# A change to a kernel

A Trainium2 kernel in Tile for eight cores. Each change is traced through the code before it is run; then its result is given, and at the end why.

## The inputs

From the reference program:

~~~python
D_MODEL = 1024
BATCH = 1
SEQ = 4096
DEPTH = 1
CHUNK = 64
N_LEFT_CHUNKS = 8
BAND = (N_LEFT_CHUNKS + 1) * CHUNK
MIX_WIDTH = D_MODEL
ATTN_WIDTH = MIX_WIDTH // 2
HEAD_DIM = 64
N_HEADS = ATTN_WIDTH // HEAD_DIM
REL_CLIP = 256
POOL_WIDTH = MIX_WIDTH - ATTN_WIDTH
POOL_WINDOWS = (2, 4, 8, 16)
N_POOL_GROUPS = len(POOL_WINDOWS)
POOL_GROUP = POOL_WIDTH // N_POOL_GROUPS
IN_WIDTH = 3 * ATTN_WIDTH + POOL_WIDTH + MIX_WIDTH
EPS = 1e-6
NEG_INF = -1e30
kernel_name = "hybrid_chunk_attn_pool_block"
_drawn_inputs = setup_float32
def setup_float32(seed: int = 0) -> dict:
    key = jax.random.key(0)
    ks = jax.random.split(key, 12)
    f32 = jnp.float32
    x = jax.random.normal(ks[0], (BATCH, SEQ, D_MODEL), f32)
    c = jax.random.normal(ks[1], (BATCH, D_MODEL), f32)
    norm_g = 1.0 + 0.02 * jax.random.normal(ks[2], (DEPTH, D_MODEL), f32)
    w_ada = 0.5 * D_MODEL ** -0.5 * jax.random.normal(ks[3], (DEPTH, D_MODEL, 3 * D_MODEL), f32)
    b_ada = 0.02 * jax.random.normal(ks[4], (DEPTH, 3 * D_MODEL), f32)
    w_in = D_MODEL ** -0.5 * jax.random.normal(ks[5], (DEPTH, D_MODEL, IN_WIDTH), f32)
    q_norm_g = 1.0 + 0.02 * jax.random.normal(ks[6], (DEPTH, HEAD_DIM), f32)
    k_norm_g = 1.0 + 0.02 * jax.random.normal(ks[7], (DEPTH, HEAD_DIM), f32)
    rel_bias = 0.5 * jax.random.normal(ks[8], (DEPTH, N_HEADS, 2 * REL_CLIP + 1), f32)
    w_pool = POOL_GROUP ** -0.5 * jax.random.normal(ks[9], (DEPTH, N_POOL_GROUPS, POOL_GROUP, POOL_GROUP), f32)
    pool_scale = 1.0 + 0.02 * jax.random.normal(ks[10], (DEPTH, POOL_WIDTH), f32)
    w_out = MIX_WIDTH ** -0.5 * jax.random.normal(ks[11], (DEPTH, MIX_WIDTH, D_MODEL), f32)
    return {"x": x, "c": c, "norm_g": norm_g, "w_ada": w_ada, "b_ada": b_ada,
            "w_in": w_in, "q_norm_g": q_norm_g, "k_norm_g": k_norm_g,
            "rel_bias": rel_bias, "w_pool": w_pool, "pool_scale": pool_scale,
            "w_out": w_out}
def setup_float32(seed=0):
    import zlib
    import numpy as np
    out = dict(_drawn_inputs(seed))
    spreads = {}
    factors = {'norm_g': 7.117,
     'b_ada': 3.612,
     'q_norm_g': 8.0,
     'k_norm_g': 8.0,
     'rel_bias': 6.399,
     'pool_scale': 8.0}
    for name, (base, spread) in spreads.items():
        noise = np.random.default_rng([zlib.crc32(name.encode()), seed]).standard_normal(out[name].shape)
        drawn = base * np.exp(spread * noise) if base else spread * noise
        out[name] = __import__('jax').numpy.asarray(drawn.astype(out[name].dtype))
    for name, factor in factors.items():
        out[name] = (out[name] * factor).astype(out[name].dtype)
    return out
def setup_inputs():
    return {k: jnp.asarray(v).astype(jnp.bfloat16) for k, v in setup_float32(0).items()}
~~~

## The kernel

This version passes the check below.

~~~python
import ml_dtypes
import numpy as np
import concourse.bass as bass
from concourse import mybir
from concourse.libnrt import (
    PhysicalAddress,
    get_dma_mask_from_physical,
    logical_to_physical_core_id,
)
from concourse.masks import make_identity
BF = mybir.dt.bfloat16
F32 = mybir.dt.float32
ACT = mybir.ActivationFunctionType
ALU = mybir.AluOpType
AX = mybir.AxisListType
POOL = mybir.EngineType.Pool
SP = mybir.EngineType.SP
N_ARMS = 512
WINDOWS = (2, 4, 8, 16)
EPS = 1e-6
MASKED = -1e30
def input_shard_spec():
    every = ("core_a", "core_b", "hbm")
    return {
        "x": (None, every, None),
        "w_ada": (None, None, every),
        "b_ada": (None, every),
    }
def _band_tables():
    s = np.arange(128)[:, None]
    t = np.arange(128)[None, :]
    t16 = np.arange(16)[None, :]
    body = np.zeros((128, 4, 128), np.float32)
    first = np.zeros((128, 4, 128), np.float32)
    prev = np.zeros((128, 4, 16), np.float32)
    for g, w in enumerate(WINDOWS):
        inside = (s <= t) & (s > t - w)
        body[:, g] = inside / w - (s == t)
        first[:, g] = inside / np.minimum(t + 1, w) - (s == t)
        prev[:, g] = ((s - 128) > (t16 - w)) / w
    flat = lambda a: a.reshape(128, -1)
    ordinary = np.concatenate([flat(body), flat(prev), np.zeros((128, 2))], axis=1)
    rank0 = np.concatenate(
        [flat(first), flat(prev) * 0, np.full((128, 2), MASKED)], axis=1
    )
    per_rank = np.stack([rank0] + [ordinary] * 7)
    return per_rank.astype(ml_dtypes.bfloat16), ordinary.astype(ml_dtypes.bfloat16)
def _targets(arm):
    rank = arm.logical % 8
    base = arm.logical - rank
    phys = [
        logical_to_physical_core_id(base + r, arm.node_id_4 & 1, trn_type="TRN2")
        for r in range(8)
    ]
    return rank, phys
def _engines(phys, src, dst):
    return get_dma_mask_from_physical(phys[src], phys[dst])
def kernel(tc, ins, outs):
    nc = tc.nc
    out = outs[0]
    x, w_in, w_out = ins["x"], ins["w_in"], ins["w_out"]
    per_rank_np, ordinary_np = _band_tables()
    per_rank_tab = nc.inline_tensor(per_rank_np, name="band_first")
    ordinary_tab = nc.inline_tensor(ordinary_np, name="band_rest")
    gate_dram = nc.dram_tensor("gate_row", [8, 128], F32)
    ext_dram = nc.dram_tensor("bias_ext", [8, 768], BF)
    recv = [nc.dram_tensor(f"recv{i}", [8, 128, 1024], BF) for i in range(4)]
    arm_phys = [logical_to_physical_core_id(r, 0, trn_type="TRN2") for r in range(8)]
    into0 = sum(bin(_engines(arm_phys, r, 0)).count("1") for r in range(1, 8))
    from contextlib import ExitStack
    with ExitStack() as es:
        cst = es.enter_context(tc.tile_pool(name="cst", bufs=1))
        big = es.enter_context(tc.tile_pool(name="big", bufs=1))
        wk = es.enter_context(tc.tile_pool(name="wk", bufs=2))
        sm = es.enter_context(tc.tile_pool(name="sm", bufs=4))
        att = es.enter_context(tc.tile_pool(name="att", bufs=3))
        ps = es.enter_context(tc.psum_pool(name="ps", bufs=1))
        def bank(b, shape=(128, 512), dt=F32):
            return ps.tile(list(shape), dt, name=f"bank{b}", offset=2048 * b)
        TR, PV = 4, 5
        fil_turn = [0]
        def filt():
            fil_turn[0] ^= 1
            return bank(6 + fil_turn[0])
        ident = cst.tile([128, 128], BF, name="ident")
        ident_f = cst.tile([24, 24], F32, name="ident_f")
        flip = cst.tile([128, 128], BF, name="flip")
        warm = cst.tile([128, 512], BF, name="warm")
        c_rows = cst.tile([8, 128], BF, name="c_rows")
        g_rows = cst.tile([8, 128], BF, name="g_rows")
        stage = cst.tile([8, 128], BF, name="stage")
        cz = cst.tile([128, 8, 9], BF, name="cz")
        gcol = cst.tile([128, 8], F32, name="gcol")
        flag = cst.tile([128, 1], F32, name="flag")
        cols = cst.tile([128, 8], F32, name="cols")
        wada = cst.tile([128, 8, 384], BF, name="wada")
        bada = cst.tile([3, 128], BF, name="bada")
        modrow = cst.tile([3, 128], F32, name="modrow")
        every = cst.tile([24, 128], F32, name="every")
        eps_t = cst.tile([128, 1], F32, name="eps_t")
        modc = cst.tile([128, 16], F32, name="modc")
        G = cst.tile([128, 8], F32, name="G")
        qg = cst.tile([128, 1], F32, name="qg")
        gate_b = cst.tile([128, 1024], F32, name="gate_b")
        bandF = cst.tile([128, 578], BF, name="bandF")
        bandR = cst.tile([128, 578], BF, name="bandR")
        ext = cst.tile([8, 768], BF, name="ext")
        rb = cst.tile([8, 513], BF, name="rb")
        wpool = cst.tile([128, 4, 128], BF, name="wpool")
        xt = big.tile([128, 4, 1024], BF, name="xt")
        hT = big.tile([128, 8, 512], BF, name="hT")
        win = big.tile([128, 8, 3072], BF, name="win")
        wout = big.tile([128, 8, 1024], BF, name="wout")
        kvo = big.tile([128, 2, 4, 512], BF, name="kvo")
        kvh = big.tile([128, 2, 4, 512], BF, name="kvh")
        qz = big.tile([128, 4, 2, 512], BF, name="qz")
        szT = big.tile([128, 8, 512], BF, name="szT")
        u = big.tile([128, 4, 512], BF, name="u")
        uh = big.tile([128, 512], BF, name="uh")
        yT = big.tile([128, 8, 512], BF, name="yT")
        bias = big.tile([128, 8, 640], BF, name="bias")
        kTo, vo = kvo[:, 0], kvo[:, 1]
        kTh, vh = kvh[:, 0], kvh[:, 1]
        es.enter_context(tc.manual_schedule())
        nc.scalar.dma_start(out=c_rows[:], in_=ins["c"][0].rearrange("(a p) -> a p", p=128))
        nc.scalar.dma_start(out=bada[:], in_=ins["b_ada"][0].rearrange("(a p) -> a p", p=128))
        nc.scalar.dma_start(out=g_rows[:], in_=ins["norm_g"][0].rearrange("(a p) -> a p", p=128))
        nc.scalar.dma_start(out=rb[:], in_=ins["rel_bias"][0])
        for half in range(2):
            nc.sync.dma_start(out=wada[:, half * 4:half * 4 + 4, :], in_=ins["w_ada"][0, half * 512:half * 512 + 512].rearrange("(k p) c -> p k c", p=128))
        for i in range(4):
            nc.sync.dma_start(out=xt[:, i, :], in_=x[0, i * 128:(i + 1) * 128, :])
        def load_win(c0, k, n, w=512):
            nc.sync.dma_start(
                out=win[:, k:k + n, c0:c0 + w],
                in_=w_in[0, k * 128:(k + n) * 128, c0:c0 + w].rearrange("(k p) c -> p k c", p=128),
            )
        load_win(512, 0, 2)
        nc.vector.memset(warm[:], 0.0)
        nc.vector.memset(eps_t[:], EPS)
        nc.vector.memset(cz[:], 0.0)
        nc.vector.memset(uh[:], 0.0)
        warm_act = sm.tile([128, 1], F32, name="ss")
        nc.scalar.activation(out=warm_act[:], in_=eps_t[:], func=ACT.Sqrt)
        make_identity(nc, ident[:])
        nc.gpsimd.memset(ident_f[:], 0.0)
        make_identity(nc, ident_f[:], nomemset=True)
        shared = [every[:], kvh[:], uh[:]] + [r[:, :, :] for r in recv]
        cc = es.enter_context(
            tc.collective(replica_groups=[list(range(8))], shared_outs=shared, sems=10)
        )
        s_mod, s_kv, s_u = cc.sems[0], cc.sems[1], cc.sems[2]
        s_out = cc.sems[3:10]
        nc.gpsimd.memset(qz[64:128, :, 0, :], 0.0)
        nc.gpsimd.memset(qz[0:64, :, 1, :], 0.0)
        def spin(n):
            w = bank(7)
            for _ in range(n):
                nc.tensor.matmul(w[:], lhsT=warm[:, 0:128], rhs=warm[:], start=True, stop=True)
        spin(6)
        pc = bank(4, (128, 1024), BF)
        nc.tensor.transpose(pc[:, 0:8], c_rows[:], ident[0:8, 0:8])
        for j in range(3):
            nc.vector.tensor_copy(out=cz[:, :, 4 * j], in_=pc[:, 0:8])
        spin(2)
        pm = bank(5)
        for k in range(8):
            for j in range(3):
                nc.tensor.matmul(pm[0:3, 0:128], lhsT=cz[:, k, 3 * j:3 * j + 3], rhs=wada[:, k, j * 128:(j + 1) * 128], start=k == 0 and j == 0, stop=k == 7 and j == 2)
        def rms_stats(i, eng):
            ss = sm.tile([128, 1], F32, name="ss2")
            junk = wk.tile([128, 1024], BF, name="junk", tag="jk")
            if eng == "act":
                nc.scalar.activation(out=junk[:], in_=xt[:, i, :], func=ACT.Square, accum_out=ss[:])
            else:
                nc.vector.tensor_tensor_reduce(out=junk[:], in0=xt[:, i, :], in1=xt[:, i, :], scale=1.0, scalar=0.0, op0=ALU.mult, op1=ALU.add, accum_out=ss[:])
            return ss
        def rms_root(ss):
            sd = sm.tile([128, 1], F32, name="sd")
            nc.scalar.activation(out=sd[:], in_=ss[:], func=ACT.Sqrt, scale=1.0 / 1024, bias=eps_t[:])
            return sd
        def rms_apply(i, sd):
            rs = sm.tile([128, 1], F32, name="rs")
            nc.vector.reciprocal(out=rs[:], in_=sd[:])
            xi = wk.tile([128, 1024], BF, name="xn", tag="xo", bufs=4)
            nc.vector.tensor_scalar(out=xi[:], in0=xt[:, i, :], scalar1=rs[:], scalar2=None, op0=ALU.mult)
            return xi
        xT = [bank(b, (128, 2, 512), BF) for b in range(4)]
        def rms_turn(i, xi):
            for k in range(8):
                nc.tensor.transpose(xT[k // 2][:, k % 2, i * 128:(i + 1) * 128], xi[:, k * 128:(k + 1) * 128], ident[:])
        sd0 = rms_root(rms_stats(0, "act"))
        nc.vector.tensor_tensor(out=modrow[:], in0=pm[0:3, 0:128], in1=bada[:], op=ALU.add)
        nc.vector.memset(win[0:1, 2, 512:513], 0.0)
        inc = cc.remote_dma_broadcast_einops(every[:], modrow[:], remote_sem=s_mod, repeat="R p f -> S (R p) f")
        load_win(512, 2, 2)
        load_win(512, 4, 2)
        load_win(512, 6, 2)
        pg = bank(4, (128, 1024), BF)
        nc.tensor.transpose(pg[:, 0:8], g_rows[:], ident[0:8, 0:8])
        ss1 = rms_stats(1, "dve")
        ss2 = rms_stats(2, "act")
        sd1 = rms_root(ss1)
        sd2 = rms_root(ss2)
        spin(2)
        rms_turn(0, rms_apply(0, sd0))
        rms_turn(1, rms_apply(1, sd1))
        nc.vector.tensor_copy(out=gcol[:], in_=pg[:, 0:8])
        sd3 = rms_root(rms_stats(3, "act"))
        rms_turn(2, rms_apply(2, sd2))
        xi = rms_apply(3, sd3)
        cc.wait_inc(s_mod, inc, acquire=[every[:]])
        pmc = bank(5)
        nc.tensor.transpose(pmc[:, 0:24], every[:], ident_f[:])
        nc.vector.scalar_tensor_tensor(out=G[:], in0=pmc[:, 8:16], scalar=1.0, in1=gcol[:], op0=ALU.add, op1=ALU.mult)
        nc.vector.tensor_copy(out=modc[:], in_=pmc[:, 0:16])
        rms_turn(3, xi)
        for k in range(8):
            src = xT[k // 2][:, k % 2, :]
            if k in (2, 3, 6, 7):
                nc.scalar.activation(out=hT[:, k, :], in_=src, func=ACT.Identity, scale=G[:, k:k + 1], bias=modc[:, k:k + 1])
            else:
                nc.vector.tensor_scalar(out=hT[:, k, :], in0=src, scalar1=G[:, k:k + 1], scalar2=modc[:, k:k + 1], op0=ALU.mult, op1=ALU.add)
        nc.sync.dma_start(out=gate_dram[:, :], in_=every[16:24, :])
        for k in range(0, 8, 4):
            load_win(1024, k, 4)
        nc.sync.dma_start(out=stage[0:4, :], in_=ins["pool_scale"][0].rearrange("(a p) -> a p", p=128))
        for row, name in ((4, "q_norm_g"), (5, "k_norm_g")):
            for half in range(2):
                nc.sync.dma_start(out=stage[row:row + 1, half * 64:(half + 1) * 64], in_=ins[name][:, :])
        nc.gpsimd.memset(flip[:], 0.0)
        nc.gpsimd.affine_select(out=flip[:], in_=flip[:], compare_op=ALU.not_equal, fill=1.0, base=-127, pattern=[[1, 128]], channel_multiplier=1)
        nc.gpsimd.tensor_copy(out=ext[:, 0:383], in_=rb[:, 0:1].to_broadcast([8, 383]))
        nc.gpsimd.tensor_copy(out=ext[:, 383:767], in_=rb[:, 0:384])
        nc.gpsimd.memset(ext[:, 767:768], 0.0)
        nc.sync.dma_start(out=ext_dram[:, :], in_=ext[:])
        for k in range(0, 8, 4):
            load_win(0, k, 4)
        pid = nc.sync.partition_id()
        nc.sync.dma_start(out=bandF[:], in_=per_rank_tab[bass.ds(pid, 1), :, :].rearrange("a p c -> (a p) c"))
        nc.sync.dma_start(out=bias[:], in_=bass.AP(ext_dram, 0, [[1, 128], [768, 8], [1, 640]]))
        for k in range(0, 8, 4):
            load_win(1536, k, 4)
        nc.sync.dma_start(out=gate_b[:], in_=bass.AP(gate_dram, 0, [[0, 128], [1, 1024]]))
        for k in range(0, 8, 4):
            load_win(2048, k, 4)
        def rows_to_cols(b, n, reverse, ms=range(4)):
            if not reverse:
                tp = bank(b, (128, 1024), BF)
                for m in ms:
                    nc.tensor.transpose(tp[:, m * 128:(m + 1) * 128], n[:, m * 128:(m + 1) * 128], ident[:])
                return tp
            tp = bank(b)
            for m in ms:
                nc.tensor.matmul(tp[:, m * 128:(m + 1) * 128], lhsT=n[:, m * 128:(m + 1) * 128], rhs=flip[:], start=True, stop=True)
            return tp
        def proj_rows(ps, i, c0, ks=range(8)):
            for k in ks:
                nc.tensor.matmul(ps, lhsT=hT[:, k, i * 128:(i + 1) * 128], rhs=win[:, k, c0:c0 + 512], start=k == 0, stop=k == 7)
        def norm_square(ps):
            sq = wk.tile([128, 512], F32, name="sq", tag="jk")
            nc.scalar.activation(out=sq[:], in_=ps, func=ACT.Square)
            return sq
        def norm_stats(sq):
            ss = sm.tile([128, 8], F32, name="hss")
            nc.vector.tensor_reduce(out=ss[:], in_=sq[:].rearrange("p (h d) -> p h d", d=64), axis=AX.X, op=ALU.add)
            sd = sm.tile([128, 8], F32, name="hsd")
            nc.scalar.activation(out=sd[:], in_=ss[:], func=ACT.Sqrt, scale=1.0 / 64, bias=eps_t[:])
            return sd
        def norm_apply(ps, sd):
            rs = sm.tile([128, 8], F32, name="hrs")
            nc.vector.reciprocal(out=rs[:], in_=sd[:])
            n = wk.tile([128, 512], BF, name="hn")
            nc.vector.tensor_tensor(
                out=n[:].rearrange("p (h d) -> p h d", d=64),
                in0=ps.rearrange("p (h d) -> p h d", d=64),
                in1=rs[:].unsqueeze(2).to_broadcast([128, 8, 64]),
                op=ALU.mult,
            )
            return n
        kp = [bank(4 + i) for i in range(4)]
        for k in range(8):
            for i in range(4):
                nc.tensor.matmul(kp[i][:], lhsT=hT[:, k, i * 128:(i + 1) * 128], rhs=win[:, k, 512:1024], start=k == 0, stop=k == 7)
        def k_out(i, n):
            tp = rows_to_cols(4 + i, n, False)
            nc.vector.tensor_copy(out=kTo[:, :, i * 128:(i + 1) * 128], in_=tp[:, 0:512].rearrange("p (m t) -> p m t", m=4))
        def do_v(i):
            vp = bank(i)
            proj_rows(vp[:], i, 1024)
            nc.scalar.copy(out=vo[:, i, :], in_=vp[:])
        sd0 = norm_stats(norm_square(kp[0][:]))
        sq1 = norm_square(kp[1][:])
        do_sq2 = lambda: norm_square(kp[2][:])
        sd1 = norm_stats(sq1)
        n0 = norm_apply(kp[0][:], sd0)
        sd2 = norm_stats(do_sq2())
        n1 = norm_apply(kp[1][:], sd1)
        sd3 = norm_stats(norm_square(kp[3][:]))
        do_v(0)
        do_v(1)
        n2 = norm_apply(kp[2][:], sd2)
        k_out(0, n0)
        n3 = norm_apply(kp[3][:], sd3)
        do_v(2)
        k_out(1, n1)
        do_v(3)
        k_out(2, n2)
        k_out(3, n3)
        nc.vector.memset(wout[0:1, 0, 0:1], 0.0)
        def send_next(srcs, dst, sem):
            for arm in tc.SwitchCoreId([POOL], n=N_ARMS):
                rank, phys = _targets(arm)
                to, frm = (rank + 1) % 8, (rank - 1) % 8
                pa = PhysicalAddress.from_phys(phys[to])
                cc.remote_dma_fused([bass.RemoteDMATransfer(
                    dma_engine_mask=_engines(phys, rank, to), srcs=[srcs],
                    dsts=[bass.Dst(dst, rid=arm.pa.rid, pnc=pa.pnc, write_sem=sem.sem)])])
                cc.wait_inc(sem, bin(_engines(phys, frm, rank)).count("1"), acquire=[dst])
        nc.gpsimd.tensor_copy(out=flag[:], in_=bandF[:, 576:577])
        nc.gpsimd.memset(bias[64:128, :, 576:640], MASKED)
        nc.gpsimd.memset(bias[0:64, :, 0:64], MASKED)
        nc.gpsimd.tensor_scalar(out=bias[:, :, 0:128], in0=bias[:, :, 0:128], scalar1=flag[:], scalar2=None, op0=ALU.add)
        nc.gpsimd.tensor_scalar(out=gate_b[:], in0=gate_b[:], scalar1=0.5, scalar2=None, op0=ALU.mult)
        send_next(kvo[:], kvh[:], s_kv)
        nc.sync.dma_start(out=wout[:], in_=w_out[0].rearrange("(k p) c -> p k c", p=128))
        for k in range(0, 8, 4):
            load_win(2560, k, 4)
        nc.sync.dma_start(out=bandR[:], in_=ordinary_tab[:, :])
        nc.sync.dma_start(out=wpool[:], in_=ins["w_pool"][0].rearrange("g i o -> i g o"))
        pcol = bank(3, (128, 1024), BF)
        nc.tensor.transpose(pcol[:, 0:6], stage[0:6, :], ident[0:6, 0:6])
        nc.vector.tensor_copy(out=cols[:, 0:6], in_=pcol[:, 0:6])
        nc.vector.scalar_tensor_tensor(out=qg[:], in0=cols[:, 4:5], scalar=0.125, in1=cols[:, 5:6], op0=ALU.mult, op1=ALU.mult)
        def q_out(i, n):
            tp = rows_to_cols(7 - i, n, True)
            for hh in range(2):
                ps64 = slice(hh * 64, (hh + 1) * 64)
                dst = qz[ps64, :, hh, i * 128:(i + 1) * 128]
                src = tp[ps64, 0:512].rearrange("p (m t) -> p m t", m=4)
                if hh == 0:
                    nc.vector.tensor_scalar(out=dst, in0=src, scalar1=qg[ps64, :], scalar2=None, op0=ALU.mult)
                else:
                    nc.scalar.activation(out=dst, in_=src, func=ACT.Copy, scale=qg[ps64, :])
        qp = {i: bank(7 - i) for i in (3, 2, 1, 0)}
        qs = lambda i: norm_stats(norm_square(qp[i][:]))
        proj_rows(qp[3][:], 3, 0)
        sd3 = qs(3)
        proj_rows(qp[2][:], 2, 0)
        n3 = norm_apply(qp[3][:], sd3)
        sd2 = qs(2)
        q_out(3, n3)
        proj_rows(qp[1][:], 1, 0)
        n2 = norm_apply(qp[2][:], sd2)
        sd1 = qs(1)
        q_out(2, n2)
        proj_rows(qp[0][:], 0, 0)
        n1 = norm_apply(qp[1][:], sd1)
        sd0 = qs(0)
        order = [(i, h) for i in (3, 2, 1, 0) for h in range(8)]
        negm, rsum, pvs, pts, ps_ = {}, {}, {}, {}, {}
        def scores(n):
            i, h = order[n]
            m, hh = divmod(h, 2)
            sps = bank(2 * (n % 2), (128, 1024))
            tok = slice(i * 128, (i + 1) * 128)
            if h == 0:
                negm[i] = sm.tile([128, 8], F32, name="negm")
                rsum[i] = sm.tile([128, 8], F32, name="rsum")
            nh = (4 - i) * 128
            nc.tensor.matmul(sps[:, 512 - nh:512], lhsT=qz[:, m, hh, tok], rhs=kTh[:, m, i * 128:512], start=True, stop=True)
            nc.tensor.matmul(sps[:, 512:512 + (i + 1) * 128], lhsT=qz[:, m, hh, tok], rhs=kTo[:, m, 0:(i + 1) * 128], start=True, stop=True)
            sp = att.tile([128, 640], F32, name="sp")
            nc.vector.tensor_tensor_reduce(
                out=sp[:], in0=sps[:, i * 128:i * 128 + 640], in1=bias[:, h, :], scale=-1.0, scalar=3.0e38,
                op0=ALU.add, op1=ALU.min, accum_out=negm[i][:, h:h + 1])
            if i > 0:
                t = 4 - i
                blk = bias[:, h, t * 128:(t + 1) * 128]
                nc.gpsimd.tensor_scalar(out=blk, in0=blk, scalar1=flag[:], scalar2=None, op0=ALU.add)
            p = att.tile([128, 640], BF, name="p")
            nc.scalar.activation(out=p[:], in_=sp[:], func=ACT.Exp, scale=-1.0, bias=negm[i][:, h:h + 1], accum_out=rsum[i][:, h:h + 1])
            ps_[n] = p
        def turn(n):
            p = ps_.pop(n)
            tp = bank(TR, (128, 1024), BF)
            for t in range(5):
                nc.tensor.transpose(tp[:, t * 128:(t + 1) * 128], p[:, t * 128:(t + 1) * 128], ident[:])
            pt = att.tile([128, 640], BF, name="pt")
            if n % 2 == 1:
                nc.scalar.copy(out=pt[:], in_=tp[:, 0:640])
            else:
                nc.vector.tensor_copy(out=pt[:], in_=tp[:, 0:640])
            pts[n] = pt
        def values(n):
            i, h = order[n]
            if h == 0:
                pvs[i] = bank(PV)
            pt = pts.pop(n)
            for t in range(5):
                w = i + t
                v = vh[:, w, h * 64:(h + 1) * 64] if w < 4 else vo[:, w - 4, h * 64:(h + 1) * 64]
                nc.tensor.matmul(pvs[i][:, h * 64:(h + 1) * 64], lhsT=pt[:, t * 128:(t + 1) * 128], rhs=v, start=t == 0, stop=t == 4)
        a_tiles = {}
        def normalise(i, h0, h1):
            if h0 == 0:
                a_tiles[i] = wk.tile([128, 512], BF, name="a")
            rinv = sm.tile([128, 8], F32, name="rinv")
            nc.vector.reciprocal(out=rinv[:, h0:h1], in_=rsum[i][:, h0:h1])
            nc.vector.tensor_tensor(
                out=a_tiles[i][:, h0 * 64:h1 * 64].rearrange("p (h d) -> p h d", d=64),
                in0=pvs[i][:, h0 * 64:h1 * 64].rearrange("p (h d) -> p h d", d=64),
                in1=rinv[:, h0:h1].unsqueeze(2).to_broadcast([128, h1 - h0, 64]), op=ALU.mult)
        def gated(i, m0, m1):
            tok = slice(i * 128, (i + 1) * 128)
            tp = rows_to_cols(TR, a_tiles[i], True, range(m0, m1))
            nc.vector.tensor_tensor(
                out=yT[:, m0:m1, tok], in0=tp[:, m0 * 128:m1 * 128].rearrange("p (m t) -> p m t", t=128),
                in1=szT[:, m0:m1, tok], op=ALU.mult)
        later = []
        def flush():
            while later:
                later.pop(0)()
        def fill_u(i):
            ps_u = filt()
            for k in range(0, 8, 2):
                proj_rows(ps_u[:], i, 1536, range(k, k + 2))
                if k == 6:
                    nc.scalar.copy(out=u[:, i, :], in_=ps_u[:])
                yield 2
        def fill_z(g):
            zp = filt()
            c0 = 2048 + g * 128
            for k in range(8):
                nc.tensor.matmul(zp[:], lhsT=win[:, k, c0:c0 + 128], rhs=hT[:, k, :], start=k == 0, stop=k == 7)
                if k == 7:
                    t = wk.tile([128, 512], F32, name="t", tag="jk")
                    nc.scalar.activation(out=t[:], in_=zp[:], func=ACT.Tanh, scale=0.5)
                    later.append(lambda: nc.vector.scalar_tensor_tensor(out=szT[:, g, :], in0=t[:], scalar=1.0, in1=zp[:], op0=ALU.add, op1=ALU.mult))
                if k % 2:
                    yield 2
        mixes = {}
        def fill_mix(g):
            mp = filt()
            ch = slice(g * 128, (g + 1) * 128)
            for i in (3, 2, 1, 0):
                band = bandF if i == 0 else bandR
                before = uh[:, ch] if i == 0 else u[:, i - 1, ch]
                nc.tensor.matmul(mp[:, i * 128:(i + 1) * 128], lhsT=u[:, i, ch], rhs=band[:, g * 128:(g + 1) * 128], start=True, stop=False)
                nc.tensor.matmul(mp[:, i * 128:i * 128 + 16], lhsT=before, rhs=band[:, 512 + g * 16:512 + (g + 1) * 16], start=False, stop=True)
            mixes[g] = wk.tile([128, 512], BF, name="mix")
            nc.scalar.copy(out=mixes[g][:], in_=mp[:])
            yield 1.2
        def fill_pool(g):
            flush()
            yp = filt()
            nc.tensor.matmul(yp[:], lhsT=wpool[:, g, :], rhs=mixes[g][:], start=True, stop=True)
            nc.vector.scalar_tensor_tensor(out=yT[:, 4 + g, :], in0=yp[:], scalar=cols[:, g:g + 1], in1=szT[:, 4 + g, :], op0=ALU.mult, op1=ALU.mult)
            yield 1
        def deliver(i, o, cs, sem):
            tok = slice(i * 128, (i + 1) * 128)
            for arm in tc.SwitchCoreId([POOL, SP], n=N_ARMS):
                rank, phys = _targets(arm)
                if rank == 0:
                    nc.gpsimd.dma_start(out=out[0, tok, cs], in_=o[:, cs])
                    cc.wait_inc(sem, into0, acquire=[recv[i][:, :, cs]])
                    nc.sync.dma_start(
                        out=out[0].rearrange("(r j p) d -> r j p d", r=8, j=4)[1:8, i, :, cs],
                        in_=recv[i][1:8, :, cs])
                else:
                    pa = PhysicalAddress.from_phys(phys[0])
                    cc.remote_dma(recv[i][rank][:, cs], o[:, cs], remote_sem=sem, pid=pa.pnc, routing_id=arm.pa.rid, dma_engine_mask=_engines(phys, rank, 0))
        def out_mm(po, i, half, ms, first, last):
            tok = slice(i * 128, (i + 1) * 128)
            for m in ms:
                nc.tensor.matmul(po[:], lhsT=yT[:, m, tok], rhs=wout[:, m, half * 512:(half + 1) * 512], start=first and m == ms[0], stop=last and m == ms[-1])
        def fill_out(i):
            o = wk.tile([128, 1024], BF, name="o", tag="xo", bufs=4)
            for half in range(2):
                cs = slice(half * 512, (half + 1) * 512)
                po = filt()
                out_mm(po, i, half, (4, 5), True, False)
                yield 2
                out_mm(po, i, half, (6, 7), False, False)
                yield 2
                out_mm(po, i, half, (0, 1), False, False)
                yield 2
                out_mm(po, i, half, (2, 3), False, True)
                def fin(po=po, cs=cs, half=half):
                    nc.vector.tensor_tensor(out=o[:, cs], in0=po[:], in1=xt[:, i, cs], op=ALU.add)
                    if half == 1:
                        deliver(i, o, slice(0, 1024), s_out[i])
                later.append(fin)
                yield 2
        last_po = []
        def fill_last():
            for half in range(2):
                last_po.append(filt())
                out_mm(last_po[half], 0, half, (4, 5, 6, 7), True, False)
                yield 4
        def chain(*gens):
            for g in gens:
                yield from g
        pace = {3: 5.3, 2: 5.3, 1: 5.2, 0: 4.0}
        fillers = chain(
            fill_u(2), fill_u(1), fill_u(0), *[fill_z(g) for g in range(5)], fill_mix(0),
            fill_z(5), fill_pool(0), fill_mix(1), fill_z(6), fill_pool(1), fill_mix(2),
            fill_z(7), fill_pool(2), fill_mix(3), fill_pool(3),
            fill_out(3), fill_out(2), fill_out(1), fill_last())
        scores(0)
        scores(1)
        u3 = bank(4)
        proj_rows(u3[:], 3, 1536)
        nc.scalar.copy(out=u[:, 3, :], in_=u3[:])
        send_next(u[112:128, 3, :], uh[112:128, :], s_u)
        q_out(1, n1)
        n0 = norm_apply(qp[0][:], sd0)
        q_out(0, n0)
        wout_jobs = [(m, half) for m in range(8) for half in range(2)]
        spent, budget = 0.0, 0.0
        for n, (i, h) in enumerate(order):
            turn(n)
            if n > 0 and h == 0:
                values(n - 1)
                normalise(i + 1, 0, 8)
            if n + 2 < 32:
                scores(n + 2)
            if h > 0:
                values(n - 1)
            flush()
            if h == (4 if i == 2 else 1) and i < 3:
                gated(i + 1, 0, 4)
            if n < 16:
                m, half = wout_jobs[n]
                w = wout[:, m, half * 512:(half + 1) * 512]
                nc.gpsimd.tensor_tensor(out=w, in0=w, in1=gate_b[:, half * 512:(half + 1) * 512], op=ALU.mult)
            if i == 0 and h == 5:
                normalise(0, 0, 4)
            if i == 0 and h == 6:
                gated(0, 0, 2)
            budget += pace[i]
            while spent < budget:
                spent += next(fillers, 99)
        for _ in fillers:
            pass
        flush()
        values(31)
        for half in range(2):
            out_mm(last_po[half], 0, half, (0, 1), False, False)
        normalise(0, 4, 8)
        gated(0, 2, 4)
        o = wk.tile([128, 1024], BF, name="o", tag="xo", bufs=4)
        for half in range(2):
            out_mm(last_po[half], 0, half, (2, 3), False, True)
            for b in range(2):
                cs = slice(half * 512 + b * 256, half * 512 + (b + 1) * 256)
                nc.vector.tensor_tensor(out=o[:, cs], in0=last_po[half][:, b * 256:(b + 1) * 256], in1=xt[:, 0, cs], op=ALU.add)
                deliver(0, o, cs, s_out[(0, 4, 5, 6)[2 * half + b]])
~~~

## The check

Each version is built for the chip and then run in the instruction-level simulator with its race detector on. The run must end, and the outputs must be finite and agree with the reference within bounds. A version can fail by a data race, a semaphore race, a deadlock, NaN or inf, wrong values, a read of memory that it has not written, or a refusal by the build. The simulator fills memory that was never written with NaN and refuses most reads of bytes that still belong to an earlier tile. Tile gives a tile its slot at its first write; tiles of one tag take their slots in the order in which the code first writes them, while other ready work may be reordered; a deadlock over slots is found when the kernel is built.

## Change 1, to the kernel above

~~~diff
--- before.py
+++ after.py
@@ -64,7 +64,7 @@
     ordinary_tab = nc.inline_tensor(ordinary_np, name="band_rest")
     gate_dram = nc.dram_tensor("gate_row", [8, 128], F32)
     ext_dram = nc.dram_tensor("bias_ext", [8, 768], BF)
-    recv = [nc.dram_tensor(f"recv{i}", [8, 128, 1024], BF) for i in range(4)]
+    recv = {i: nc.dram_tensor(f"recv{i}", [8, 128, 1024], BF) for i in (2, 3)}
     arm_phys = [logical_to_physical_core_id(r, 0, trn_type="TRN2") for r in range(8)]
     into0 = sum(bin(_engines(arm_phys, r, 0)).count("1") for r in range(1, 8))
     from contextlib import ExitStack
@@ -77,11 +77,11 @@
         ps = es.enter_context(tc.psum_pool(name="ps", bufs=1))
         def bank(b, shape=(128, 512), dt=F32):
             return ps.tile(list(shape), dt, name=f"bank{b}", offset=2048 * b)
-        TR, PV = 4, 5
+        PV = 5
         fil_turn = [0]
-        def filt():
-            fil_turn[0] ^= 1
-            return bank(6 + fil_turn[0])
+        def filt(shape=(128, 512), dt=F32):
+            fil_turn[0] += 1
+            return bank((4, 6, 7)[fil_turn[0] % 3], shape, dt)
         ident = cst.tile([128, 128], BF, name="ident")
         ident_f = cst.tile([24, 24], F32, name="ident_f")
         flip = cst.tile([128, 128], BF, name="flip")
@@ -93,7 +93,7 @@
         gcol = cst.tile([128, 8], F32, name="gcol")
         flag = cst.tile([128, 1], F32, name="flag")
         cols = cst.tile([128, 8], F32, name="cols")
-        wada = cst.tile([128, 8, 384], BF, name="wada")
+        wada = cst.tile([128, 8, 384], BF, name="wada", tag="wg")
         bada = cst.tile([3, 128], BF, name="bada")
         modrow = cst.tile([3, 128], F32, name="modrow")
         every = cst.tile([24, 128], F32, name="every")
@@ -101,7 +101,6 @@
         modc = cst.tile([128, 16], F32, name="modc")
         G = cst.tile([128, 8], F32, name="G")
         qg = cst.tile([128, 1], F32, name="qg")
-        gate_b = cst.tile([128, 1024], F32, name="gate_b")
         bandF = cst.tile([128, 578], BF, name="bandF")
         bandR = cst.tile([128, 578], BF, name="bandR")
         ext = cst.tile([8, 768], BF, name="ext")
@@ -110,6 +109,7 @@
         xt = big.tile([128, 4, 1024], BF, name="xt")
         hT = big.tile([128, 8, 512], BF, name="hT")
         win = big.tile([128, 8, 3072], BF, name="win")
+        recv_sb = {i: big.tile([128, 7, 1024], BF, name=f"recv_sb{i}") for i in (0, 1)}
         wout = big.tile([128, 8, 1024], BF, name="wout")
         kvo = big.tile([128, 2, 4, 512], BF, name="kvo")
         kvh = big.tile([128, 2, 4, 512], BF, name="kvh")
@@ -145,12 +145,14 @@
         make_identity(nc, ident[:])
         nc.gpsimd.memset(ident_f[:], 0.0)
         make_identity(nc, ident_f[:], nomemset=True)
-        shared = [every[:], kvh[:], uh[:]] + [r[:, :, :] for r in recv]
+        shared = [every[:], kvh[:], uh[:]] + [recv[i][:, :, :] for i in (2, 3)] + [recv_sb[i][:] for i in (0, 1)]
         cc = es.enter_context(
             tc.collective(replica_groups=[list(range(8))], shared_outs=shared, sems=10)
         )
         s_mod, s_kv, s_u = cc.sems[0], cc.sems[1], cc.sems[2]
         s_out = cc.sems[3:10]
+        nc.gpsimd.memset(flip[:], 0.0)
+        nc.gpsimd.affine_select(out=flip[:], in_=flip[:], compare_op=ALU.not_equal, fill=1.0, base=-127, pattern=[[1, 128]], channel_multiplier=1)
         nc.gpsimd.memset(qz[64:128, :, 0, :], 0.0)
         nc.gpsimd.memset(qz[0:64, :, 1, :], 0.0)
         def spin(n):
@@ -182,7 +184,7 @@
         def rms_apply(i, sd):
             rs = sm.tile([128, 1], F32, name="rs")
             nc.vector.reciprocal(out=rs[:], in_=sd[:])
-            xi = wk.tile([128, 1024], BF, name="xn", tag="xo", bufs=4)
+            xi = wk.tile([128, 1024], BF, name="xn", tag="xo", bufs=3)
             nc.vector.tensor_scalar(out=xi[:], in0=xt[:, i, :], scalar1=rs[:], scalar2=None, op0=ALU.mult)
             return xi
         xT = [bank(b, (128, 2, 512), BF) for b in range(4)]
@@ -228,8 +230,6 @@
         for row, name in ((4, "q_norm_g"), (5, "k_norm_g")):
             for half in range(2):
                 nc.sync.dma_start(out=stage[row:row + 1, half * 64:(half + 1) * 64], in_=ins[name][:, :])
-        nc.gpsimd.memset(flip[:], 0.0)
-        nc.gpsimd.affine_select(out=flip[:], in_=flip[:], compare_op=ALU.not_equal, fill=1.0, base=-127, pattern=[[1, 128]], channel_multiplier=1)
         nc.gpsimd.tensor_copy(out=ext[:, 0:383], in_=rb[:, 0:1].to_broadcast([8, 383]))
         nc.gpsimd.tensor_copy(out=ext[:, 383:767], in_=rb[:, 0:384])
         nc.gpsimd.memset(ext[:, 767:768], 0.0)
@@ -241,16 +241,15 @@
         nc.sync.dma_start(out=bias[:], in_=bass.AP(ext_dram, 0, [[1, 128], [768, 8], [1, 640]]))
         for k in range(0, 8, 4):
             load_win(1536, k, 4)
+        gate_b = cst.tile([128, 1536], F32, name="gate_b", tag="wg")[:, 0:1024]
         nc.sync.dma_start(out=gate_b[:], in_=bass.AP(gate_dram, 0, [[0, 128], [1, 1024]]))
         for k in range(0, 8, 4):
             load_win(2048, k, 4)
-        def rows_to_cols(b, n, reverse, ms=range(4)):
+        def rows_to_cols(tp, n, reverse, ms=range(4)):
             if not reverse:
-                tp = bank(b, (128, 1024), BF)
                 for m in ms:
                     nc.tensor.transpose(tp[:, m * 128:(m + 1) * 128], n[:, m * 128:(m + 1) * 128], ident[:])
                 return tp
-            tp = bank(b)
             for m in ms:
                 nc.tensor.matmul(tp[:, m * 128:(m + 1) * 128], lhsT=n[:, m * 128:(m + 1) * 128], rhs=flip[:], start=True, stop=True)
             return tp
@@ -283,7 +282,7 @@
             for i in range(4):
                 nc.tensor.matmul(kp[i][:], lhsT=hT[:, k, i * 128:(i + 1) * 128], rhs=win[:, k, 512:1024], start=k == 0, stop=k == 7)
         def k_out(i, n):
-            tp = rows_to_cols(4 + i, n, False)
+            tp = rows_to_cols(bank(4 + i, (128, 1024), BF), n, False)
             nc.vector.tensor_copy(out=kTo[:, :, i * 128:(i + 1) * 128], in_=tp[:, 0:512].rearrange("p (m t) -> p m t", m=4))
         def do_v(i):
             vp = bank(i)
@@ -333,7 +332,7 @@
         nc.vector.tensor_copy(out=cols[:, 0:6], in_=pcol[:, 0:6])
         nc.vector.scalar_tensor_tensor(out=qg[:], in0=cols[:, 4:5], scalar=0.125, in1=cols[:, 5:6], op0=ALU.mult, op1=ALU.mult)
         def q_out(i, n):
-            tp = rows_to_cols(7 - i, n, True)
+            tp = rows_to_cols(bank(7 - i), n, True)
             for hh in range(2):
                 ps64 = slice(hh * 64, (hh + 1) * 64)
                 dst = qz[ps64, :, hh, i * 128:(i + 1) * 128]
@@ -370,7 +369,7 @@
             nh = (4 - i) * 128
             nc.tensor.matmul(sps[:, 512 - nh:512], lhsT=qz[:, m, hh, tok], rhs=kTh[:, m, i * 128:512], start=True, stop=True)
             nc.tensor.matmul(sps[:, 512:512 + (i + 1) * 128], lhsT=qz[:, m, hh, tok], rhs=kTo[:, m, 0:(i + 1) * 128], start=True, stop=True)
-            sp = att.tile([128, 640], F32, name="sp")
+            sp = att.tile([128, 640], F32, name="sp", bufs=2)
             nc.vector.tensor_tensor_reduce(
                 out=sp[:], in0=sps[:, i * 128:i * 128 + 640], in1=bias[:, h, :], scale=-1.0, scalar=3.0e38,
                 op0=ALU.add, op1=ALU.min, accum_out=negm[i][:, h:h + 1])
@@ -383,10 +382,10 @@
             ps_[n] = p
         def turn(n):
             p = ps_.pop(n)
-            tp = bank(TR, (128, 1024), BF)
+            tp = bank(2 * (n % 2), (128, 1024), BF)
             for t in range(5):
                 nc.tensor.transpose(tp[:, t * 128:(t + 1) * 128], p[:, t * 128:(t + 1) * 128], ident[:])
-            pt = att.tile([128, 640], BF, name="pt")
+            pt = att.tile([128, 640], BF, name="pt", bufs=2)
             if n % 2 == 1:
                 nc.scalar.copy(out=pt[:], in_=tp[:, 0:640])
             else:
@@ -413,7 +412,7 @@
                 in1=rinv[:, h0:h1].unsqueeze(2).to_broadcast([128, h1 - h0, 64]), op=ALU.mult)
         def gated(i, m0, m1):
             tok = slice(i * 128, (i + 1) * 128)
-            tp = rows_to_cols(TR, a_tiles[i], True, range(m0, m1))
+            tp = rows_to_cols(filt(), a_tiles[i], True, range(m0, m1))
             nc.vector.tensor_tensor(
                 out=yT[:, m0:m1, tok], in0=tp[:, m0 * 128:m1 * 128].rearrange("p (m t) -> p m t", t=128),
                 in1=szT[:, m0:m1, tok], op=ALU.mult)
@@ -463,19 +462,22 @@
                 rank, phys = _targets(arm)
                 if rank == 0:
                     nc.gpsimd.dma_start(out=out[0, tok, cs], in_=o[:, cs])
-                    cc.wait_inc(sem, into0, acquire=[recv[i][:, :, cs]])
-                    nc.sync.dma_start(
-                        out=out[0].rearrange("(r j p) d -> r j p d", r=8, j=4)[1:8, i, :, cs],
-                        in_=recv[i][1:8, :, cs])
+                    landed = recv[i][1:8, :, cs] if i in recv else recv_sb[i][:, :, cs]
+                    cc.wait_inc(sem, into0, acquire=[landed])
+                    dst = out[0].rearrange("(r j p) d -> j r p d", r=8, j=4)[i, 1:8, :, cs]
+                    if i not in recv:
+                        dst = dst.rearrange("r p d -> p r d")
+                    nc.sync.dma_start(out=dst, in_=landed)
                 else:
                     pa = PhysicalAddress.from_phys(phys[0])
-                    cc.remote_dma(recv[i][rank][:, cs], o[:, cs], remote_sem=sem, pid=pa.pnc, routing_id=arm.pa.rid, dma_engine_mask=_engines(phys, rank, 0))
+                    there = recv[i][rank][:, cs] if i in recv else recv_sb[i][:, rank - 1, cs]
+                    cc.remote_dma(there, o[:, cs], remote_sem=sem, pid=pa.pnc, routing_id=arm.pa.rid, dma_engine_mask=_engines(phys, rank, 0))
         def out_mm(po, i, half, ms, first, last):
             tok = slice(i * 128, (i + 1) * 128)
             for m in ms:
                 nc.tensor.matmul(po[:], lhsT=yT[:, m, tok], rhs=wout[:, m, half * 512:(half + 1) * 512], start=first and m == ms[0], stop=last and m == ms[-1])
         def fill_out(i):
-            o = wk.tile([128, 1024], BF, name="o", tag="xo", bufs=4)
+            o = wk.tile([128, 1024], BF, name="o", tag="xo", bufs=3)
             for half in range(2):
                 cs = slice(half * 512, (half + 1) * 512)
                 po = filt()
@@ -501,12 +503,11 @@
         def chain(*gens):
             for g in gens:
                 yield from g
-        pace = {3: 5.3, 2: 5.3, 1: 5.2, 0: 4.0}
+        pace = {3: 5.0, 2: 5.0, 1: 5.0, 0: 3.2}
         fillers = chain(
-            fill_u(2), fill_u(1), fill_u(0), *[fill_z(g) for g in range(5)], fill_mix(0),
+            fill_u(1), fill_u(0), *[fill_z(g) for g in range(5)], fill_mix(0),
             fill_z(5), fill_pool(0), fill_mix(1), fill_z(6), fill_pool(1), fill_mix(2),
-            fill_z(7), fill_pool(2), fill_mix(3), fill_pool(3),
-            fill_out(3), fill_out(2), fill_out(1), fill_last())
+            fill_z(7), fill_pool(2), fill_mix(3), fill_pool(3), fill_out(3), fill_out(2), fill_out(1), fill_last())
         scores(0)
         scores(1)
         u3 = bank(4)
@@ -515,18 +516,17 @@
         send_next(u[112:128, 3, :], uh[112:128, :], s_u)
         q_out(1, n1)
         n0 = norm_apply(qp[0][:], sd0)
+        for _ in fill_u(2):
+            pass
         q_out(0, n0)
         wout_jobs = [(m, half) for m in range(8) for half in range(2)]
         spent, budget = 0.0, 0.0
         for n, (i, h) in enumerate(order):
             turn(n)
+            if n > 0:
+                values(n - 1)
             if n > 0 and h == 0:
-                values(n - 1)
                 normalise(i + 1, 0, 8)
-            if n + 2 < 32:
-                scores(n + 2)
-            if h > 0:
-                values(n - 1)
             flush()
             if h == (4 if i == 2 else 1) and i < 3:
                 gated(i + 1, 0, 4)
@@ -539,8 +539,14 @@
             if i == 0 and h == 6:
                 gated(0, 0, 2)
             budget += pace[i]
+            placed = n + 2 >= 32
             while spent < budget:
+                if not placed and spent >= budget - 2.1:
+                    scores(n + 2)
+                    placed = True
                 spent += next(fillers, 99)
+            if not placed:
+                scores(n + 2)
         for _ in fillers:
             pass
         flush()
@@ -549,7 +555,7 @@
             out_mm(last_po[half], 0, half, (0, 1), False, False)
         normalise(0, 4, 8)
         gated(0, 2, 4)
-        o = wk.tile([128, 1024], BF, name="o", tag="xo", bufs=4)
+        o = wk.tile([128, 1024], BF, name="o", tag="xo", bufs=3)
         for half in range(2):
             out_mm(last_po[half], 0, half, (2, 3), False, True)
             for b in range(2):
~~~

### Trace

1. The diff, hunk by hunk.
- `recv` becomes a dict of DRAM buffers for i = 2, 3.
- `TR` (bank 4) goes. `filt` now cycles `(4, 6, 7)` by `fil_turn[0] % 3`.
- `wada` and `gate_b` share tag `wg` in the bufs=1 pool `cst`.
- `recv_sb` adds two SBUF tiles [128, 7, 1024] BF for i = 0, 1, which join `shared`.
- The `flip` build moves earlier on Pool.
- Tag `xo` drops from 4 to 3 slots, `sp` and `pt` from 3 to 2.
- `rows_to_cols` takes a tile: `k_out` and `q_out` keep their banks, and `gated` takes `filt()`.
- `turn` uses bank 0 or 2, the first bank of a `scores` pair.
- `deliver` splits its landing place by i.
- `pace` becomes 5.0/5.0/5.0/3.2, and `fill_u(2)` leaves the chain to run before `q_out(0, n0)`.
- The loop puts `values(n - 1)` before `scores(n + 2)`, which is now placed among the fillers.

2. Does SBUF hold it? With 32-byte padding, `cst` is 16224 bytes: `wg` 6144, the bands 2 x 1184, `ext` 1536, `rb` 1056, `wpool` and `warm` 1024 each, and 3072 for the rest. `big` is 7 x 8192 + 49152 + 28672 + 16384 + 4096 + 1024 + 10240 = 166912. `wk` is 4096 + 6144 + 3 x 2048 = 16384, `sm` 10 x 128 = 1280, and `att` 5120 + 3840 + 2560 = 11520. The sum is 212320. The Trainium skill's SBUF page leaves about 208 KiB after the descriptor scratch. It fits by about 500 bytes, unless the builder takes space unseen here.

3. Can `gate_b` overwrite `wada` too soon? Both are 6144 bytes per partition. The first write of `gate_b` is a DMA on SP. The last read of `wada` is the `pm` matmuls, emitted before it and feeding `every`, which feeds `gate_dram`, the DMA's source. Closed by that chain and by the tag.

4. Is the new landing legal? A sender writes `recv_sb[i][:, rank - 1, cs]`, so ranks 1..7 fill slots 0..6. Rank 0 waits `into0` and reads `recv_sb[i][:, :, cs]` into a destination rearranged `p r d`. Partitions lead on the SBUF side, so dim 0 alone carries them. The four calls for i = 0 use `s_out` 0, 4, 5, 6 with disjoint columns. Nothing breaks here.

5. Do three `xo` slots hang? First writes go xn0 slot 0, xn1 slot 1, xn2 slot 2, xn3 slot 0, o3 slot 1, o2 slot 2, o1 slot 0, o0 slot 1. xn3 needs `rms_turn(0, ...)`, emitted earlier. o0 needs the sends of o3 to have read it; these are emitted earlier, and no rank's o3 waits on o0. No cycle arises. How a remote send's source read is tracked is not printed.

6. Does `turn` on the score bank collide? `turn(n)` needs `sps` n free, and its last reader is the reduce that made `sp`, which `p` depends on anyway. `scores(n + 2)` reuses the pair after the copy into `pt`, emitted before it. `sp` n+2 needs exp n, and `pt` n needs `values(n - 2)`, emitted in trip n-1. All these point backwards.

7. Is bank 6 free for the early `fill_u(2)`? `fil_turn` goes to 1, giving bank 6. `qp[1]` was there, then the `q_out(1, n1)` tile; both have their last readers emitted before. `qp[0]` is in bank 7, untouched. `u3` holds bank 4 and its copy is emitted earlier. Closed.

8. Can a `filt` tile still be live three calls later? A bank returns on every third call, so it is enough that each tile has all its uses emitted before then. `fill_z` and each half of `fill_out` finish within 8 units and their deferred readers run at the next `flush`. In the `fill_z` and `fill_out` stretches, at 5 units a trip, about one new tile comes per trip and a half, plus a `gated` now and then, so the third call comes after the flush; among the mixes `fill_pool` itself flushes before it calls `filt`. The long-lived ones are `last_po[0]` and `last_po[1]`, which stay open to the end of the kernel. The question is how many `filt()` calls fall after `last_po[0]`.

9. Cost ahead of `fill_last()`: `fill_u` 2 x 8 = 16, `fill_z` 8 x 8 = 64, `fill_mix` 4 x 1.2 = 4.8, `fill_pool` 4, `fill_out` 3 x 16 = 48. The total is 136.8.
Budget: after trip 23 it is 24 x 5.0 = 120. Trip 24 gives 123.2, trip 28 gives 136.0, trip 29 gives 139.2, trip 30 gives 142.4, trip 31 gives 145.6.

10. Last trips by hand.
- n = 28: `spent` reaches 134.8, below 136.0, so one more step brings 136.8, and it stops.
- n = 29 (i 0, h 5): 136.8 < 139.2, so `next` enters `fill_last`: `last_po.append(filt())`, call it bank A, m = 4..7 with `start`, yield 4, `spent` 140.8.
- n = 30 (h 6): before the fillers, `gated(0, 0, 2)` runs and `filt()` gives bank B. Then 140.8 < 142.4 and `last_po[1]` takes bank C; `spent` is 144.8.
- n = 31: 144.8 < 145.6, the generator ends, and 99 is added.
- Tail: `values(31)`, `out_mm` with (0, 1) into A and C, `normalise(0, 4, 8)`, `gated(0, 2, 4)`. Its `filt()` is the third call after A, and 3 mod 3 = 0, so it is bank A again.
No threshold is near enough for float rounding to matter.

11. What follows? `bank` makes a new tile of the same name and offset in a bufs=1 pool. Its first write is the flip matmul in `rows_to_cols`, which needs `last_po[0]` released. That tile is used afterwards by `out_mm(last_po[half], 0, half, (2, 3), False, True)` and by the `tensor_tensor` reading `last_po[half]`. Those matmuls read `yT[:, 2:4, 0:128]`, written by the multiply in `gated(0, 2, 4)`, which reads the new tile. So the new tile waits for `last_po[0]`, and `last_po[0]` waits for the new tile. In program order on TensorE the flip matmul also sits ahead of the matmuls it waits on. In the earlier version `gated` had `TR`, which no filler touched.

12. Remaining places, briefly. `fill_out(1)` reads `yT` m = 0, 1 first in trip 25, when `spent` is 124.8; `gated(1, 0, 4)` is emitted earlier in that trip (h 1), so the bytes are written. `fill_out(2)` starts at 104.8, in trip 20, after `gated(2, ...)` at trip 17. `flip` at its new place precedes all its readers.

13. Weighing. The cycle over bank A is fixed by the emission order and holds on every schedule and every rank. The margin of about 500 bytes and the source tracking in step 5 are only possible troubles. A slot cycle caught when the kernel is built is what should be met first. The forecast is a deadlock.

Verdict before the run: it deadlocks (chance of passing: 5 in 100).

### Result

The version deadlocked.

~~~text
concourse.bass_interp.DeadlockException: Deadlock detected!
Tile bank7_5581 (needed by I-5582, InstMatmult from kernel.py::254) is waiting for a slot of tag 'offset=14336 bytes=2048 bufs=1 align_bytes=32' of pool 'ps' (bufs=1); all of that tag's slots are held by bank7_5522.
If the tiles on a line above must be live at the same time, raise bufs= for their tag or give some of them another tag.
If tiles on the same bytes must be live at the same time, give one of them other bytes, for example with offset= or a larger ring window.
Core 0, ins I-5583, InstMatmult from kernel.py::254 deadlocked waiting for instruction I-5582, InstMatmult from kernel.py::254 to start in instruction I-5583
Core 0, ins I-5584, InstTensorTensor from kernel.py::416 deadlocked waiting for instruction I-5582, InstMatmult from kernel.py::254 to complete in instruction I-5584
Core 0, ins I-5584, InstTensorTensor from kernel.py::416 deadlocked waiting for instruction I-5583, InstMatmult from kernel.py::254 to complete in instruction I-5584
Core 0, ins I-5586, InstMatmult from kernel.py::478 deadlocked waiting for instruction I-5584, InstTensorTensor from kernel.py::416 to complete in instruction I-5586
Core 0, ins I-5586, InstMatmult from kernel.py::478 deadlocked waiting for instruction I-5583, InstMatmult from kernel.py::254 to start in instruction I-5586
Core 0, ins I-5587, InstMatmult from kernel.py::478 deadlocked waiting for instruction I-5584, InstTensorTensor from kernel.py::416 to complete in instruction I-5587
Core 0, ins I-5587, InstMatmult from kernel.py::478 deadlocked waiting for instruction I-5586, InstMatmult from kernel.py::478 to start in instruction I-5587
Core 0, ins I-5588, InstTensorTensor from kernel.py::563 deadlocked waiting for instruction I-5587, InstMatmult from kernel.py::478 to complete in instruction I-5588
[cut]
~~~

## Trying a fix

Steps 10 and 11 found this. Bank A is bank 7: `bank7_5522` is `last_po[0]`, the 29th `filt()` call, and `bank7_5581` is the 32nd, first written by I-5582. The tail's `gated(0, 2, 4)` needs bytes outside the rotation; bank 0, last read for `pt` 30, is free.

~~~diff
--- before.py
+++ after.py
@@ -411,7 +411,7 @@
                 in0=pvs[i][:, h0 * 64:h1 * 64].rearrange("p (h d) -> p h d", d=64),
                 in1=rinv[:, h0:h1].unsqueeze(2).to_broadcast([128, h1 - h0, 64]), op=ALU.mult)
-        def gated(i, m0, m1):
+        def gated(i, m0, m1, take=filt):
             tok = slice(i * 128, (i + 1) * 128)
-            tp = rows_to_cols(filt(), a_tiles[i], True, range(m0, m1))
+            tp = rows_to_cols(take(), a_tiles[i], True, range(m0, m1))
             nc.vector.tensor_tensor(
                 out=yT[:, m0:m1, tok], in0=tp[:, m0 * 128:m1 * 128].rearrange("p (m t) -> p m t", t=128),
@@ -555,5 +555,5 @@
             out_mm(last_po[half], 0, half, (0, 1), False, False)
         normalise(0, 4, 8)
-        gated(0, 2, 4)
+        gated(0, 2, 4, lambda: bank(0))
         o = wk.tile([128, 1024], BF, name="o", tag="xo", bufs=3)
         for half in range(2):
~~~

Bank 0 last holds the `turn(30)` tile, whose copy into `pt` is emitted before the tail; no later `scores` or `turn` takes it. Banks 7 and 6 then stay with `last_po` until the final adds, so the cycle is gone. The other `gated` calls are unchanged, and their tiles finish before the third call. Left over is the unsimulated risk of the SBUF landing in `recv_sb`; it looks sound by the code. Chance of passing: 85 in 100.

The patched version passed the check.

The run confirms that the tail's slot cycle is gone and that the rest of the change passes the check; the patched version was not run on a chip. The patch cures the fault for the check and gives up no part of the change: every other `filt()` call keeps the rotation. The cause's "needs bytes outside the rotation" is too strong: bank 4, whose `gated(0, 0, 2)` tile has its reader emitted earlier, would also do.

## Why change 1 failed

The rule is that a bufs=1 slot passes to a new tile only after the old tile's release; the message states the wait for the slot, and the cycle closes through `yT`: the closing `out_mm` (I-5586) waits for the multiply in `gated` (I-5584). It closes through TensorE's order as well, since I-5586 also waits for the flip matmul I-5583 to start. `filt()` hands out banks with no regard to whether the old tile is still open. Before the change, `gated` had `TR`, bank 4, outside the banks 6 and 7 of `filt`, so its tile could not meet `last_po`.

On a chip. The build stops while the instructions are being ordered, so no program exists and nothing reaches a chip.

The trace in hindsight. The forecast was right. Step 10 decided it, by counting `filt()` calls past `last_po[0]` to "bank A again"; step 11 closed the cycle through `yT`. The budgets recount: 136.8 units precede `fill_last`, and trips 28 to 31 allow 136.0, 139.2, 142.4 and 145.6. The trace left A unnamed; 28 calls come before it (3 in `fill_u`, 8 in `fill_z`, 4 in `fill_mix`, 4 in `fill_pool`, 6 in `fill_out`, 3 in `gated`), and 29 mod 3 is 2, which is bank 7. Step 2's margin of about 500 bytes and step 5's source tracking rested on builder behaviour not printed; the patched version leaves those lines alone and passed, which settles both for that check.

To carry over. When a scratch use joins a round-robin of single-slot PSUM banks, count the calls between the first write and last read of every accumulator left open in that rotation. If the bank comes round inside that span, the new tile waits for the accumulator's release. That is a deadlock when the accumulator's remaining uses need the new tile, through data as here or because its first write stands ahead of them in one engine's fixed order.
